# A change to a kernel

A Trainium2 kernel in raw Bass. Each change is traced through the code before it is run; then its result is given, and at the end why.

## The inputs

From the reference program:

~~~python
D_MODEL = 1024
BATCH = 1
SEQ = 256
DEPTH = 2
M_HEADS = 4
M_HEAD_DIM = 256
M_WIDTH = M_HEADS * M_HEAD_DIM
M_CHUNK = 128
CONV_WIDTH = 5
ATT_SLOTS = 8
ATT_HEAD_DIM = 64
ATT_PATTERNS = ((128, 1), (512, 4), (2048, 16))
N_PATTERNS = 3
ATT_HEADS = ATT_SLOTS * N_PATTERNS
ATT_WIDTH = ATT_HEADS * ATT_HEAD_DIM
ATT_OUT = ATT_SLOTS * ATT_HEAD_DIM
D_FF = -(-8 * D_MODEL // (3 * 256)) * 256
DN_ALPHA = (2 * DEPTH) ** 0.25
DN_BETA = (8 * DEPTH) ** -0.25
LN_EPS = 1e-5
NEG = -1e30
IN_SECTIONS = (2 * M_WIDTH, M_WIDTH, M_WIDTH, 4 * M_HEADS, 3 * ATT_WIDTH, 2 * D_MODEL)
N_IN = sum(IN_SECTIONS)
CTX_LEN = 256
GRID_W = 64
N_MIXERS = 4
MLP_HIDDEN = 4 * D_MODEL
N_MOD = 6
NORM_EPS = 1e-6
NEG_INF = -1e30
ATTN_HEADS = 16
ATTN_KV_HEADS = 4
ATTN_GROUP = ATTN_HEADS // ATTN_KV_HEADS
HEAD_DIM = D_MODEL // ATTN_HEADS
WINDOW = 128
ATTN_BLOCK = 128
ROPE_BASE = 10000.0
ROPE_AXIS_DIM = HEAD_DIM // 2
ROPE_FREQS = ROPE_AXIS_DIM // 2
GLA_HEADS = 4
GLA_VAL_DIM = D_MODEL
def setup_inputs(seed=0):
    out = dict(first_inputs(seed))
    for name, value in second_inputs(seed + 1).items():
        if name != "x":
            out[name + "_2"] = value
    return out
def setup_inputs(seed=0):
    import zlib
    import numpy as np
    out = dict(_drawn_inputs(seed))
    spreads = {}
    factors = {'conv_w': 5.326,
     'conv_b': 58.199,
     'gn_w': 8.0,
     'b_ada': 5.21,
     'g_pre_mix_2': 4.575,
     'g_post_mix_2': 6.206,
     'g_pre_mlp_2': 6.005,
     'g_post_mlp_2': 6.824,
     'attn_sink_2': 8.0,
     'gla_gate_bias_2': 3.632,
     'gla_g_norm_2': 40.021}
    for name, (base, spread) in spreads.items():
        noise = np.random.default_rng([zlib.crc32(name.encode()), seed]).standard_normal(out[name].shape)
        drawn = base * np.exp(spread * noise) if base else spread * noise
        out[name] = jnp.asarray(drawn.astype(out[name].dtype))
    for name, factor in factors.items():
        out[name] = (out[name] * factor).astype(out[name].dtype)
    return out
~~~

## The kernel

This version passes the check below. Parts that the changes do not touch are left out, as marked.

~~~python
import concourse.bass as bass
import concourse.mybir as mybir
import numpy as np
from contextlib import ExitStack
F32 = mybir.dt.float32
ALU = mybir.AluOpType
ACT = mybir.ActivationFunctionType
AX = mybir.AxisListType
P = 128
D = 1024
KD = D // P
T = 256
NT = T // P
DEPTH = 2
PW = 512
LN_EPS = 1e-5
# ... lines 17 to 20 left out
M_WIDTH = M_HEADS * M_DIM
# ... lines 22 to 59 left out
    for half in range(2):
# ... lines 61 to 102 left out
def first_constants():
    i = np.arange(P)
    ident = np.eye(P)
# ... lines 106 to 114 left out
    for tt in range(NT):
        rows = tc[tt * P:tt * P + P]
        for g, (win, dil) in enumerate(PATTERNS):
            cols = np.arange(T) if g == 0 else rows
# ... lines 119 to 126 left out
    at, out = 0, {}
# ... lines 128 to 133 left out
M, ARENA = memory([("RING", RING * KH * PW), ("ADAW", ADA_SLOTS * 2 * CK), ("JUNK", CK), ("CROW", 3 * CK),
# ... lines 135 to 142 left out
STAGES = [*(f"layer {l}" for l in range(DEPTH)), "attn", "gla"]
def minis(n):
    return [(h, s) for h in range(M_HEADS) for s, lag in ((3, 5), (2, 4), (1, 3), (0, 1)) if n == 2 * h + lag]
class Progress:
    phase = ""
    def __init__(self, engine, marks):
        self.engine, self.marks, self.count, self.phase_now = engine, marks, 0, ""
    def step(self, name=None):
        self.count += 1
        if name is not None:
            self.marks[Progress.phase, self.engine, name] = self.count
        return 1
    def drained(self, key):
        if key is None:
            return self.step()
        self.marks[Progress.phase, "drainer", key] = self.engine
        return self.step(key + " drained")
    def at(self, name):
        return self.marks.get((Progress.phase, self.engine, name), 1)
    def start(self, phase):
        self.over()
        Progress.phase, self.count, self.phase_now = phase, 0, phase
# ... lines 165 to 167 left out
    def of(self, phase, name):
        return self.marks.get((phase, self.engine, name), 1)
def program(nc, a, out, marks):
    with ExitStack() as ctx:
# ... lines 172 to 175 left out
        pe_of, act_of, dve_of = ({s: sem(f"{e}_done {s}") for s in STAGES} for e in ("pe", "act", "dve"))
# ... lines 177 to 185 left out
        params_in, prev_in = sem("params_in"), sem("prev_in")
        small_in, par2_in = sem("small_in"), sem("par2_in")
        PE, AC, DV = (Progress(n, marks) for n in ("pe", "act", "dve"))
# ... lines 189 to 200 left out
        ident, ones, upper, lower = (cst[:, P * i:P * i + P] for i in range(4))
# ... lines 202 to 206 left out
        colA, colB, colT = (area(M["COLS"] + KD * i, KD) for i in range(3))
        grow = area(M["GROW"], 2, D)
        H = area(M["H"], NT, D)
# ... lines 210 to 216 left out
        stats = area(M["STAT"], 24)
        mv = area(M["STAT"] + 24, NT, 2)
        rstd = area(M["STAT"] + 28, NT)
        UT = area(M["UT"], KD, T)
# ... lines 221 to 225 left out
        VM = area(M["VM"], NT, M_WIDTH)
# ... lines 227 to 231 left out
        SC = [area(M["QK"] + NT * PW * i, NT, PW) for i in range(2)]
# ... lines 233 to 241 left out
        var, newton = area(M["GATE"] + 240, NT), area(M["GATE"] + 242, NT)
# ... lines 243 to 266 left out
        X = area(M2["X"], 4, D)
# ... lines 268 to 323 left out
        def settled(engine, stage):
            engine.wait_ge(pe_of[stage], PE.of(stage, "end"))
            engine.wait_ge(act_of[stage], AC.of(stage, "end"))
            engine.wait_ge(dve_of[stage], DV.of(stage, "end"))
        def norm_places(tag):
            return aux({"attn": G0 + 12288, "gla": G0, "attn mlp": M2["UT2"], "gla mlp": M2["UT2"]}[tag])
        def tile(key):
            return banks[marks.get((Progress.phase, "bank", key), 0)]
        block = ctx.enter_context(nc.Block())
        @block.tensor
        def _(pe):
            st = {"next": 0, "tenant": {}, "held": set(), "panel": 0, "free": 0}
            def open_tile(key):
                b = st["next"]
                while b in st["held"]:
                    b = (b + 1) % 8
                st["next"] = (b + 1) % 8
                if b in st["tenant"]:
                    drained(*st["tenant"][b])
                st["tenant"][b] = key, Progress.phase
                marks[Progress.phase, "bank", key] = b
                return banks[b]
            def mm(out, lhsT, rhs, start=True, stop=True, done=None, t=False):
                if t:
                    ins = nc.tensor.transpose(out, lhsT, rhs)
                else:
                    ins = nc.tensor.matmul(out, lhsT, rhs, start=start, stop=stop)
                if done:
                    ins.then_inc(pe_done, PE.step(done + " full"))
                elif st["free"]:
                    ins.then_inc(panels_free, st["free"])
                    st["free"] = 0
            def panel(k=KD):
                w = []
                for h in range(0, k, KH):
                    n = st["panel"]
                    st["panel"] += 1
                    pe.wait_ge(panel_in[n % RING], 16 * (n // RING + 1))
                    w += [ring[:, n % RING, i, :] for i in range(min(KH, k - h))]
                return w
            def wide():
                n = st["panel"]
                st["panel"] += 1
                pe.wait_ge(panel_in[n % RING], 16 * (n // RING + 1))
                return ring[:, n % RING, :, :].rearrange("p a b -> p (a b)")
            def release(w):
                st["free"] += -(-len(w) // KH)
            def drained(key, stage=None):
                stage = stage or Progress.phase
                who = marks.get((stage, "drainer", key))
                if who == "act":
                    pe.wait_ge(act_of[stage], AC.of(stage, key + " drained"))
                if who == "dve":
                    pe.wait_ge(dve_of[stage], DV.of(stage, key + " drained"))
            def feature_tiles(key, w, n, x, k=KD, cols=0):
                ps = open_tile(key)
                for j in range(2):
                    for i in range(k):
                        mm(ps[:, j * T:j * T + T], w[i][:, cols + (2 * n + j) * P:cols + (2 * n + j + 1) * P], x[:, i, :],
                           start=(i == 0), stop=(i == k - 1), done=key if j == 1 and i == k - 1 else None)
# ... lines 384 to 388 left out
            def transposes(tag):
                for i in range(4):
                    key = f"{tag} {i}"
                    ps = open_tile(key)
# ... lines 393 to 398 stand in the diff
                    pe.wait_ge(dve_of[stage or Progress.phase], DV.of(stage or Progress.phase, "next " + key if stage else key))
                    for j in range(4):
                        col = cols[:, 4 * half + j:4 * half + j + 1]
                        mm(ps[:, j * P:j * P + P], col.to_broadcast([P, P]), ident, done=f"{key} {half}" if j == 3 else None)
            def pe_mini(h, s):
# ... lines 404 to 413 left out
                elif s == 1:
# ... lines 415 to 419 left out
                elif s == 2:
                    pe.wait_ge(act_done, AC.at(f"PTT {h} drained"))
                    if h == 0:
                        for n in range(4):
                            pe.wait_ge(act_done, AC.at(f"VM {n} drained"))
                    ps = open_tile(f"HV {h}")
                    for tt in range(NT):
                        for i in range(NT):
                            mm(ps[:, tt * T:tt * T + T], PTm[:, i, tt * P:tt * P + P], VM[:, i, h * M_DIM:(h + 1) * M_DIM],
                               start=(i == 0), stop=(i == 1), done=f"HV {h}" if tt and i else None)
                else:
                    pe.wait_ge(dve_done, DV.at(f"hn {h}"))
                    ps = open_tile(f"HT {h}")
                    for j in range(4):
                        mm(ps[:, j * P:j * P + P], hn[:, j % 2, (j // 2) * P:(j // 2) * P + P], ident, t=True,
                           done=f"HT {h}" if j == 3 else None)
            pe.sem_inc(panels_free, RING)
            pe.wait_ge(cst_in, 16)
            for l in range(DEPTH):
                PE.start(f"layer {l}")
# ... lines 440 to 471 stand in the diff
                for tt in range(NT):
                    for i in range(KD):
                        mm(ps[:, tt * 16:tt * 16 + 16], UT[:, i, tt * P:tt * P + P], w_gate[:, i, :],
                           start=(i == 0), stop=(i == KD - 1), done="G" if tt == 1 and i == KD - 1 else None)
                for p in range(4):
                    w = panel()
                    for n in range(2):
                        feature_tiles(f"QK {2 * p + n}", w, n, UT)
# ... lines 480 to 489 left out
                    release(w)
# ... lines 491 to 507 left out
                def scores(u):
# ... lines 509 to 511 left out
                    for tt in range(NT):
                        keys = [f"SC {2 * u + e} {tt}" for e in range(2)]
                        tiles = [open_tile(k) for k in keys]
# ... lines 515 to 578 left out
                for p in range(2):
                    for name in ("GA", "GB", "WA", "WB")[2 * (p == 0):]:
                        w = panel(A_OUT // P if name == "WB" else KD)
# ... lines 582 to 586 left out
                        for n in range(2):
                            x, k = {"WA": (SIG, KD), "WB": (OAT, A_OUT // P)}.get(name, (UT, KD))
                            feature_tiles(f"{name} {2 * p + n}", w, n, x, k)
                        release(w)
                pe.wait_ge(dve_done, DV.at("mix 3"))
                for p in range(2):
                    w = panel()
# ... lines 594 to 605 stand in the diff
                        w3 = w3 or panel()
                        feature_tiles(f"W3 {j}", w3, n, UT)
                        j += 1
                    release(w1 + w3)
                gate_row("g2", adac[:, 5, :])
                for p in range(2):
                    keys = [f"W2 {p} {tt}" for tt in range(NT)]
                    tiles = [open_tile(k) for k in keys]
                    for kg in range(3):
                        kn = min(KD, FFT - KD * kg)
                        w = panel(kn)
                        if kg == 0 and p == 0:
                            pe.wait_ge(dve_done, DV.at("W3 10 drained"))
                        for tt in range(NT):
                            for i in range(kn):
                                k = KD * kg + i
                                mm(tiles[tt][:, :PW], GT[:, k, tt * P:tt * P + P], w[i], start=(k == 0),
                                   stop=(k == FFT - 1), done=keys[tt] if k == FFT - 1 else None)
                        release(w)
                    if p == 0 and l == DEPTH - 1:
                        for j in range(4):
# ... lines 627 to 629 left out
                            for i in range(4):
                                ft, tt = 2 * j + i // 2, i % 2
                                mm(ps[:, i * P:i * P + P], ctx_early[:, tt, ft * P:ft * P + P], dgc[:, tt, :],
                                   done=key if i == 3 else None)
            def normed_transposes(tag, dg, tiles_):
                per = 4 // tiles_
                for j in range(KD // per):
                    key = f"{tag} {j}"
                    ps = open_tile(key)
                    for e in range(per):
                        for tt in range(tiles_):
                            pe.wait_ge(dve_done, DV.at(f"dg {tag} {tt}"))
                            ft = per * j + e
# ... lines 643 to 650 left out
            def mlp(tag, tiles_, extra):
                wide = tiles_ * P
# ... lines 653 to 668 left out
                for p in range(2):
                    keys = [f"{tag} out {p} {tt}" for tt in range(tiles_)]
                    tiles = [open_tile(k) for k in keys]
# ... lines 672 to 691 left out
                ps = open_tile("V" + key)
# ... lines 693 to 701 left out
            for tt in range(NT):
                pe.wait_ge(dve_done, DV.at(f"dg X {tt}"))
                for h in range(2):
                    key = f"X {tt} {h}"
                    ps = open_tile(key)
                    for e in range(4):
                        ft = 4 * h + e
# ... lines 709 to 740 left out
            def scores(t):
                pe.wait_ge(dve_done, DV.at(f"rope {t}"))
                for tt in range(2):
                    keys = [f"SL {t} {e} {tt}" for e in range(2)]
                    tiles = [open_tile(k) for k in keys]
# ... lines 746 to 748 left out
                keys = [f"SX {t} {e}" for e in range(2)]
                tiles = [open_tile(k) for k in keys]
# ... lines 751 to 951 left out
        def _(act):
            def func(out, x, f, **kw):
                return nc.scalar.activation(out, x, f, **kw)
            def drain(key, out, f=ACT.Copy):
                return nc.scalar.activation(out, tile(key)[:, :out.free_size()], f)
            def modulated(tag, i):
                act.wait_ge(pe_done, PE.at(f"{tag} {i} full"))
                ps = tile(f"{tag} {i}")
                for j in range(2):
                    ft = 2 * i + j
                    func(UT[:, ft, :], ps[:, j * T:j * T + T], ACT.Identity, scale=colA[:, ft:ft + 1],
                        bias=colB[:, ft:ft + 1]).then_inc(
                        act_done, AC.drained(f"{tag} {i}" if j else None))
            def gate_row(key, x):
                for half in range(2):
                    act.wait_ge(pe_done, PE.at(f"{key} {half} full"))
                    drain(f"{key} {half}", grow[:, x, PW * half:PW * half + PW]).then_inc(
                        act_done, AC.drained(f"{key} {half}"))
            def context_root(tt):
# ... lines 971 to 973 left out
                func(roots[:, 1, 2 + tt:3 + tt], xsq[:, 2 + tt:3 + tt], ACT.Sqrt, scale=1.0 / D, bias=RMS_EPS).then_inc(
                    act_done, AC.step(f"C x root {tt}"))
            def context_modulated(j):
                act.wait_ge(pe_done, PE.at(f"C {j} full"))
                ps = tile(f"C {j}")
                for e in range(2):
                    ft = 2 * j + e
                    func(UT2[:, ft, T:], ps[:, e * T:e * T + T], ACT.Identity, scale=colX[:, 1, ft:ft + 1],
                        bias=adacx[:, 0, ft:ft + 1]).then_inc(act_done, AC.drained(f"C {j}" if e else None))
# ... lines 983 to 988 stand in the diff
            def act_mini(h, s):
                if s == 0:
                    act.wait_ge(dve_done, DV.at(f"negmax {h}"))
                    for j in range(4):
                        func(Am[:, j // 2, j % 2, :], Am[:, j // 2, j % 2, :], ACT.Exp, bias=small[:, 1, j:j + 1]).then_inc(
                            act_done, AC.step())
                    func(small[:, 3, :], small[:, 2, :], ACT.Exp, scale=-1.0).then_inc(act_done, AC.step(f"exp {h}"))
                elif s == 1:
# ... lines 997 to 1001 left out
                elif s == 2:
                    root(f"head {h}")
            def layer_params(l):
                act.dma_start(area(par, NPAR), a["params"][l]).then_inc(params_in, 16)
                if l:
                    act.dma_start(rows[:, :, :].rearrange("p a b -> p (a b)"),
                                  a["ln_prev"][l].partition_broadcast(P)).then_inc(prev_in, 16)
            layer_params(0)
            for l in range(DEPTH):
# ... lines 1011 to 1018 stand in the diff
                    root("x")
                    for i in range(1, 4):
                        act.wait_ge(pe_done, PE.at(f"T {i} full"))
                        drain(f"T {i}", UT[:, 2 * i:2 * i + 2, :].rearrange("p a b -> p (a b)")).then_inc(
                            act_done, AC.drained(f"T {i}"))
# ... lines 1024 to 1032 stand in the diff
                        drain(f"O {nj}", SIG[:, 2 * nj:2 * nj + 2, :].rearrange("p a b -> p (a b)"), ACT.Sigmoid).then_inc(
                            act_done, AC.drained(f"O {nj}"))
                    else:
                        n = nj - 4
                        if n == 0 and l:
                            act.wait_ge(dve_done, DV.at("h T"))
                        act.wait_ge(pe_done, PE.at(f"VM {n} full"))
                        drain(f"VM {n}", VM[:, n % 2, PW * (n // 2):PW * (n // 2) + PW]).then_inc(
                            act_done, AC.drained(f"VM {n}"))
# ... lines 1042 to 1046 left out
                func(gw[:, 1, :], gw[:, 0, :], ACT.Exp, scale=-1.0).then_inc(act_done, AC.step())
                act.wait_ge(act_done, AC.count)
                func(gw[:, 2, :], gw[:, 1, :], ACT.Ln, bias=1.0).then_inc(act_done, AC.step("softplus"))
# ... lines 1050 to 1074 left out
                def exponentials_of(u):
                    for n in (2 * u, 2 * u + 1):
                        act.wait_ge(dve_done, DV.at(f"slot negmax {n}"))
                        for tt in range(NT):
                            func(SC[n % 2][:, tt, :], SC[n % 2][:, tt, :], ACT.Exp, scale=A_DIM ** -0.5,
                                bias=att[:, n % 2, 1, tt:tt + 1], accum_out=att[:, n % 2, 2, tt:tt + 1]).then_inc(
# ... lines 1081 to 1119 left out
                values(2)
                opened(1, 1)
                turned(3)
                values(3)
                for b in range(2):
# ... lines 1125 to 1137 stand in the diff
                    act.dma_start(area(par2, NP2), a["gate_ranks"]).then_inc(par2_in, 16)
                for j in range(FFT // 2):
                    if j >= 4:
                        act.wait_ge(dve_done, DV.at(f"W3 {j - 4} drained"))
                    act.wait_ge(pe_done, PE.at(f"W1 {j} full"))
                    drain(f"W1 {j}", sg[:, j % 4, :], ACT.Silu).then_inc(act_done, AC.drained(f"W1 {j}"))
                gate_row("g2", 1)
                if l == DEPTH - 1:
                    act.wait_ge(dve_done, DV.at("W3 10 drained"))
                    act.wait_ge(params_in, 16 + 32 * DEPTH)
                    for tt in range(NT):
                        context_root(tt)
# ... lines 1150 to 1159 stand in the diff
                act.wait_ge(pe_done, PE.at(f"{tag} {half} {tt} full"))
                ps = tile(f"{tag} {half} {tt}")
                act.wait_ge(act_done, AC.count)
                func(norm_places(at)[3][:, :PW], ps[:, :PW], ACT.Square, accum_out=ssq[:, half, tt:tt + 1]).then_inc(
                    act_done, AC.step())
            def x_root(tag, at, tt):
# ... lines 1166 to 1169 left out
                func(roots[:, 1, tt:tt + 1], xsq[:, tt:tt + 1], ACT.Sqrt, scale=1.0 / D, bias=RMS_EPS).then_inc(
                    act_done, AC.step(f"{tag} x root {tt}"))
            def norm_roots(tag, at, tiles_, after):
# ... lines 1173 to 1175 left out
                func(aux1[:, :tiles_], ssq[:, 0, :tiles_], ACT.Identity, scale=1.0 / D, bias=RMS_EPS).then_inc(act_done, AC.step())
                for tt in range(tiles_):
                    squares(tag, at, tt, 1)
                    act.wait_ge(act_done, AC.count)
                    func(roots[:, 0, tt:tt + 1], ssq[:, 1, tt:tt + 1], ACT.Sqrt, scale=1.0 / D, bias=aux1[:, tt:tt + 1]).then_inc(
# ... lines 1181 to 1184 left out
            def modulated2(tag, j, tiles_, sec):
                act.wait_ge(pe_done, PE.at(f"{tag} {j} full"))
                ps = tile(f"{tag} {j}")
                if tiles_ == 4:
                    for x, sh in ((0, adac), (1, adacx)):
                        func(UT2[:, j, x * T:x * T + T], ps[:, x * T:x * T + T], ACT.Identity, scale=colX[:, x, j:j + 1],
                            bias=sh[:, sec, j:j + 1]).then_inc(
                            act_done, AC.drained(f"{tag} {j}" if x else None))
                else:
                    for e in range(2):
                        ft = 2 * j + e
                        func(UT2[:, ft, :T], ps[:, e * T:e * T + T], ACT.Identity, scale=colX[:, 0, ft:ft + 1],
                            bias=adac[:, sec, ft:ft + 1]).then_inc(
# ... lines 1198 to 1219 left out
            for tt, h in ((0, 0), (0, 1), (1, 0)):
                act.wait_ge(pe_done, PE.at(f"X {tt} {h} full"))
                ps = tile(f"X {tt} {h}")
                for e in range(4):
                    ft = 4 * h + e
                    func(UT2[:, ft, tt * P:tt * P + P], ps[:, e * P:e * P + P], ACT.Identity, scale=colX[:, 0, ft:ft + 1],
                        bias=adac[:, 0, ft:ft + 1]).then_inc(act_done, AC.drained(f"X {tt} {h}" if e == 3 else None))
# ... lines 1227 to 1250 left out
            def context_exps(t, e):
# ... lines 1252 to 1256 left out
                for tt in range(2):
                    func(con[:, tt, :], ps[:, tt * T:tt * T + T], ACT.Exp, scale=HD ** -0.5,
                        bias=st_[:, 1, 2 + tt:3 + tt], accum_out=st_[:, 2, 2 + tt:3 + tt]).then_inc(
# ... lines 1260 to 1390 left out
        def _(dve):
            V = nc.vector
            st = {"ada": 0}
            def tt_(out, x, y, op):
                return V.tensor_tensor(out, x, y, op)
            def ts(out, x, s1, s2, op0, op1=None):
                return V.tensor_scalar(out, x, s1, s2, op0, op1) if op1 is not None else V.tensor_scalar(out, x, s1, None, op0)
# ... lines 1398 to 1417 left out
            def columns(tag, sec, at=None):
                c = slice(0, KD) if at is None else slice(2 * at, 2 * at + 2)
                g = ln_cols[:, 0 if tag == "T" else 2, c]
                b = ln_cols[:, 1 if tag == "T" else 3, c]
                dve.wait_ge(dve_done, DV.count)
                ts(colT[:, c], adac[:, sec + 1, c], 1.0, None, ALU.add).then_inc(dve_done, DV.step())
                dve.wait_ge(dve_done, DV.count)
                tt_(colA[:, c], colT[:, c], g, ALU.mult).then_inc(dve_done, DV.step())
                tt_(colB[:, c], colT[:, c], b, ALU.mult).then_inc(dve_done, DV.step())
                dve.wait_ge(dve_done, DV.count)
                tt_(colB[:, c], colB[:, c], adac[:, sec, c], ALU.add).then_inc(
                    dve_done, DV.step(f"cols {tag}" if at is None else f"cols {tag} {at}"))
            def modulated(tag, i):
                dve.wait_ge(pe_done, PE.at(f"{tag} {i} full"))
                ps = tile(f"{tag} {i}")
                for j in range(2):
                    ft = 2 * i + j
# ... lines 1435 to 1441 stand in the diff
                for tt in range(NT):
                    tt_(H[:, tt, :], H[:, tt, :], rows[:, 1, :], ALU.add).then_inc(
                        dve_done, DV.step(f"h {tag}" if tt else None))
            def moments(tt):
                for half in range(2):
                    o = 12 * tt + 6 * half
                    V.bn_stats(stats[:, o:o + 6], H[:, tt, PW * half:PW * half + PW]).then_inc(dve_done, DV.step())
            def reciprocal_root(r, root, v, t):
                V.reciprocal(r, root).then_inc(dve_done, DV.step())
                dve.wait_ge(dve_done, DV.count)
                tt_(t, r, r, ALU.mult).then_inc(dve_done, DV.step())
                dve.wait_ge(dve_done, DV.count)
# ... lines 1454 to 1459 stand in the diff
                    V.bn_aggr(mv[:, tt, :], stats[:, 12 * tt:12 * tt + 12]).then_inc(
                        dve_done, DV.step(name + " moments" if tt else None))
                dve.wait_ge(dve_done, DV.count)
                ts(var, mv[:, :, 1], LN_EPS, None, ALU.add).then_inc(dve_done, DV.step())
                dve.wait_ge(act_done, AC.at(name + " root"))
                dve.wait_ge(dve_done, DV.count)
                reciprocal_root(rstd[:, :], rstd[:, :], var, newton)
                dve.wait_ge(dve_done, DV.count)
                for tt in range(NT):
                    ts(H[:, tt, :], H[:, tt, :], mv[:, tt, 0:1], rstd[:, tt:tt + 1], ALU.subtract, ALU.mult).then_inc(
                        dve_done, DV.step(name if tt else None))
            def residual(key, tt, half, g):
                n = 2 * half + tt
# ... lines 1473 to 1476 left out
                tt_(lnt[:, n % 2, :], ps[:, :], grow[:, g, PW * half:PW * half + PW], ALU.mult).then_inc(
# ... lines 1478 to 1480 left out
                stt(x, x, ALPHA, lnt[:, n % 2, :], ALU.mult, ALU.add).then_inc(dve_done, DV.step())
                dve.wait_ge(dve_done, DV.count)
                V.bn_stats(stats[:, 12 * tt + 6 * half:12 * tt + 6 * half + 6], x).then_inc(dve_done, DV.step())
# ... lines 1484 to 1574 left out
            def normalise_affine(name, tt):
                c = slice(tt, tt + 1)
                dve.wait_ge(dve_done, DV.count)
                V.bn_aggr(mv[:, tt, :], stats[:, 12 * tt:12 * tt + 12]).then_inc(dve_done, DV.step(f"{name} moments {tt}"))
                dve.wait_ge(dve_done, DV.count)
                ts(var[:, c], mv[:, tt, 1:2], LN_EPS, None, ALU.add).then_inc(dve_done, DV.step())
                if tt == 0:
                    dve.wait_ge(prev_in, 16 * DEPTH)
                stt(H[:, tt, :], H[:, tt, :], mv[:, tt, 0:1], rows[:, 0, :], ALU.subtract, ALU.mult).then_inc(
                    dve_done, DV.step())
                dve.wait_ge(act_done, AC.at(f"{name} root {tt}"))
                dve.wait_ge(dve_done, DV.count)
                reciprocal_root(rstd[:, c], rstd[:, c], var[:, c], newton[:, c])
                dve.wait_ge(dve_done, DV.count)
                stt(H[:, tt, :], H[:, tt, :], rstd[:, c], rows[:, 1, :], ALU.mult, ALU.add).then_inc(
                    dve_done, DV.step(f"x {tt}"))
            def gate(key):
                marks[Progress.phase, "dve", key] = DV.count
            dve.sem_inc(ada_free, ADA_SLOTS)
            def ada_turn(q, conds, cols=(0, 1)):
                n = st["ada"]
                st["ada"] += cols[-1] == 1
                ada(q, n, conds, cols)
            for l in range(DEPTH):
# ... lines 1599 to 1606 stand in the diff
                    tt_(crow[:, 0, :D], crow[:, 0, :D], csig[0], ALU.mult).then_inc(dve_done, DV.step())
                    dve.wait_ge(x_in, 16)
                    for tt in range(NT):
                        moments(tt)
                    normalise("x")
                    for i in range(4):
# ... lines 1613 to 1618 left out
                        if i == 0:
                            dve.wait_ge(params_in, 16)
                        columns("T", 0, i)
                        if i:
                            dve.wait_ge(act_done, AC.at(f"T {i} drained"))
                            dve.wait_ge(dve_done, DV.count)
                            for ft in (2 * i, 2 * i + 1):
# ... lines 1626 to 1637 stand in the diff
                    ada_turn(q, [("ada", 0)])
                    if q == 11:
                        gate("g1")
                turns = turns[ADA_EARLY[l]:]
                dve.wait_ge(pe_done, PE.at("G full"))
                ps = tile("G")
                for tt in range(NT):
                    tt_(gz[:, tt, :], ps[:, tt * 16:tt * 16 + 16], bg_row, ALU.add).then_inc(
# ... lines 1646 to 1650 left out
                stt(gw[:, 3, :], z, 0.0, gw[:, 2, :], ALU.min, ALU.subtract).then_inc(dve_done, DV.step("lf"))
                for n in range(8):
# ... lines 1653 to 1658 left out
                    for j in range(2):
                        ts(cb[j], ps[:, j * T:j * T + T], w[j][:, 2:3], conv_b[:, 2 * n + j:2 * n + j + 1], ALU.mult,
                            ALU.add).then_inc(
# ... lines 1662 to 1692 left out
                for u in range(SLOTS // 2):
                    for n in (2 * u, 2 * u + 1):
# ... lines 1695 to 1705 left out
                        ts(att[:, n % 2, 1, :], att[:, n % 2, 0, :], -A_DIM ** -0.5, None, ALU.mult).then_inc(
                            dve_done, DV.step(f"slot negmax {n}"))
                    for n in (2 * u, 2 * u + 1):
                        dve.wait_ge(act_done, AC.at(f"slot exp {n}"))
                        V.reciprocal(att[:, n % 2, 3, :], att[:, n % 2, 2, :]).then_inc(dve_done, DV.step())
                        dve.wait_ge(dve_done, DV.count)
                        for tt in range(NT):
                            ts(SC[n % 2][:, tt, :], SC[n % 2][:, tt, :], att[:, n % 2, 3, tt:tt + 1], None, ALU.mult).then_inc(
                                dve_done, DV.step(f"probs {n}" if tt else None))
                for p in range(2):
# ... lines 1716 to 1722 left out
                    for n in range(2):
                        j = 2 * p + n
                        dve.wait_ge(pe_done, PE.at(f"WB {j} full"))
                        ps = tile(f"WB {j}")
                        dve.wait_ge(act_done, AC.at(f"GB {j} drained"))
                        x = MIX[:, 2 * j:2 * j + 2, :].rearrange("p a b -> p (a b)")
                        tt_(sg[:, 2 * n + 1, :], ps[:, :], sg[:, 2 * n + 1, :], ALU.mult).then_inc(
# ... lines 1730 to 1743 stand in the diff
                    dve.wait_ge(pe_done, PE.at(f"W3 {j} full"))
                    ps = tile(f"W3 {j}")
                    dve.wait_ge(act_done, AC.at(f"W1 {j} drained"))
                    tt_(GT[:, 2 * j:2 * j + 2, :].rearrange("p a b -> p (a b)"), ps[:, :], sg[:, j % 4, :], ALU.mult).then_inc(
                        dve_done, DV.drained(f"W3 {j}"))
# ... lines 1749 to 1752 left out
                    for q in {3: (0,), 4: (1,), 5: (2,), 6: (3,), 7: (4,), 8: (5,), 9: (6,), 10: (7,)}.get(j, ()):
                        ada_turn(q, [("next", 0)] if l + 1 < DEPTH else [("next", 1), ("nextx", 2)])
                if l == DEPTH - 1:
# ... lines 1756 to 1758 left out
                    diagonal("C", dgc, xsq[:, 2:4], roots[:, 1, 2:4], rst[:, 1, 2:4], 0, 2)
                    marks[Progress.phase, "dve", "dg C"] = DV.count
                    for q in range(8, 16):
                        ada_turn(q, [("ada", 1), ("adax", 2)])
# ... lines 1763 to 1776 stand in the diff
                if tiles_ == 4:
                    for x, sh in ((0, adac), (1, adacx)):
                        ts(UT2[:, j, x * T:x * T + T], ps[:, x * T:x * T + T], colX[:, x, j:j + 1], sh[:, sec, j:j + 1],
                            ALU.mult, ALU.add).then_inc(
                            dve_done, DV.drained(f"{tag} {j}" if x else None))
                else:
                    for e in range(2):
                        ft = 2 * j + e
                        ts(UT2[:, ft, :T], ps[:, e * T:e * T + T], colX[:, 0, ft:ft + 1], adac[:, sec, ft:ft + 1], ALU.mult,
                            ALU.add).then_inc(
                            dve_done, DV.drained(f"{tag} {j}" if e else None))
            def post(tag, at, tiles_, rows_used, rows_sem, n, after=None, dg=None):
# ... lines 1789 to 1793 left out
                for tt in range(tiles_):
                    dve.wait_ge(act_done, AC.at(f"{tag} root {tt}"))
                    dve.wait_ge(dve_done, DV.count)
                    stt(mean_sq[:, 0:1], ssq[:, 1, tt:tt + 1], 1.0 / D, aux1[:, tt:tt + 1], ALU.mult, ALU.add).then_inc(
# ... lines 1798 to 1820 left out
            for e in range(4):
                ft = 4 + e
# ... lines 1823 to 2038 left out
def host_layout(inputs):
    def tiles(v):
# ... lines 2041 to 2090 left out
def kernel(**inputs):
# ... lines 2092 to 2094 left out
    marks = {}
# ... lines 2096 to 2102 left out
~~~

## The check

Each version is built for the chip and then run in the instruction-level simulator with its race detector on. The run must end, and the outputs must be finite and agree with the reference within bounds. A version can fail by a data race, a semaphore race, a deadlock, NaN or inf, wrong values, a read of memory that it has not written, or a refusal by the build. The simulator fills memory that was never written with NaN and refuses most reads of bytes that still belong to an earlier tile. The race detector takes semaphore waits and drains, with what follows from them, as order. Queue order serves between TensorE's matmuls and transposes, except in the row-tile case below; on another engine it does not order a compute instruction's write after an earlier compute instruction's read, whatever the distance. It also counts as data races, when nothing orders them, two engines on one PSUM bank and 32-partition quadrant, reads included; two matmuls from different row tiles of one tiling mode into one bank and quadrant; and two Pool instructions in which different Q7 cores both read or both write the same 16 partitions, the cores being counted from each operand's start partition. A wait on an engine's compute instruction covers its earlier compute instructions. Most reads of SBUF or PSUM bytes last written under another tensor's name are refused, padding included.

## Change 1, to the kernel above

~~~diff
--- before.py
+++ after.py
@@ -393,6 +393,25 @@
                     for j in range(4):
                         ft, tt = 2 * i + j // 2, j % 2
                         mm(ps[:, j * P:j * P + P], H[:, tt, ft * P:ft * P + P], ident, t=True, done=key if j == 3 else None)
+            def tile_transposes(tag, tt):
+                for h in range(2):
+                    key = f"{tag} {tt} {h}"
+                    ps = open_tile(key)
+                    for e in range(4):
+                        ft = 4 * h + e
+                        mm(ps[:, e * P:e * P + P], H[:, tt, ft * P:ft * P + P], ident, t=True, done=key if e == 3 else None)
+            def half_tiles(keys, ws, n, tt, tiles):
+                for key, w in zip(keys, ws):
+                    if tt == 0:
+                        tiles[key] = open_tile(key)
+                    ps = tiles[key]
+                    for j in range(2):
+                        for i in range(KD):
+                            if i % 4 == 0 and j == 0:
+                                drained(f"U {tt} {i // 4}")
+                            mm(ps[:, j * T + tt * P:j * T + tt * P + P], w[i][:, (2 * n + j) * P:(2 * n + j + 1) * P],
+                               UT[:, i, tt * P:tt * P + P], start=(i == 0), stop=(i == KD - 1),
+                               done=key if tt and j == 1 and i == KD - 1 else None)
             def gate_row(key, cols, stage=None):
                 for half in range(2):
                     ps = open_tile(f"{key} {half}")
@@ -440,32 +459,49 @@
                 stage = f"layer {l}"
                 pe_done, act_done, dve_done = pe_of[stage], act_of[stage], dve_of[stage]
                 if l:
-                    settled(pe, f"layer {l - 1}")
+                    pe.wait_ge(dve_of[f"layer {l - 1}"], DV.of(f"layer {l - 1}", "ln2 0"))
+                    tile_transposes("T", 0)
+                o_keys, v_keys = [f"O {i}" for i in range(4)], [f"VM {i}" for i in range(4)]
+                tiles, wides = {}, {}
+                def values_of(k, n):
+                    if k == 0:
+                        tiles[v_keys[n]] = open_tile(v_keys[n])
+                    tt = n % 2
+                    mm(tiles[v_keys[n]][:, :], UT[:, k, tt * P:tt * P + P], wides[k][:, PW * (n // 2):PW * (n // 2) + PW],
+                       start=(k == 0), stop=(k == KD - 1), done=v_keys[n] if k == KD - 1 else None)
                 if l == 0:
                     pe.wait_ge(dve_done, DV.at("x"))
-                transposes("T")
-                o_keys, v_keys = [f"O {i}" for i in range(4)], [f"VM {i}" for i in range(4)]
-                tiles = []
+                    transposes("T")
+                else:
+                    for k in range(4):
+                        wides[k] = wide()
+                        if k == 0:
+                            drained("T 0 0")
+                        for n in (0, 2):
+                            values_of(k, n)
+                    pe.wait_ge(dve_of[f"layer {l - 1}"], DV.of(f"layer {l - 1}", "ln2 1"))
+                    tile_transposes("T", 1)
                 for k in range(KD):
-                    w = wide()
-                    if k % 2 == 0 and (l or k == 0):
-                        drained(f"T {k // 2}")
-                    elif k % 2 == 0:
+                    if k not in wides:
+                        wides[k] = wide()
+                    if l and k % 4 == 0:
+                        drained(f"T 1 {k // 4}")
+                        drained(f"T 0 {k // 4}")
+                    elif l == 0 and k == 0:
+                        drained("T 0")
+                    elif l == 0 and k % 2 == 0:
                         pe.wait_ge(dve_done, DV.at(f"mod {k // 2}"))
                     for n in range(4):
                         if k == 0:
-                            tiles.append(open_tile(o_keys[n]))
+                            tiles[o_keys[n]] = open_tile(o_keys[n])
                         for j in range(2):
                             c = M_WIDTH + (2 * n + j) * P
-                            mm(tiles[n][:, j * T:j * T + T], w[:, c:c + P], UT[:, k, :], start=(k == 0 and j == 0),
-                               stop=(k == KD - 1 and j == 1),
+                            mm(tiles[o_keys[n]][:, j * T:j * T + T], wides[k][:, c:c + P], UT[:, k, :],
+                               start=(k == 0 and j == 0), stop=(k == KD - 1 and j == 1),
                                done=o_keys[n] if j and k == KD - 1 else None)
                     for n in range(4):
-                        if k == 0:
-                            tiles.append(open_tile(v_keys[n]))
-                        tt = n % 2
-                        mm(tiles[4 + n][:, :], UT[:, k, tt * P:tt * P + P], w[:, PW * (n // 2):PW * (n // 2) + PW],
-                           start=(k == 0), stop=(k == KD - 1), done=v_keys[n] if k == KD - 1 else None)
+                        if l == 0 or k >= 4 or n % 2:
+                            values_of(k, n)
                     st["free"] += 1
                 ps = open_tile("G")
                 pe.wait_ge(params_in, l * 32 + 16)
@@ -594,12 +630,18 @@
                     for tt in range(NT):
                         token_tile(f"WO {p} {tt}", w, tt, MIX)
                     release(w)
-                pe.wait_ge(dve_done, DV.at("ln1"))
-                transposes("U")
-                for i in range(4):
-                    drained(f"U {i}")
-                j = 0
-                for p in range(6):
+                pe.wait_ge(dve_done, DV.at("ln1 0"))
+                tile_transposes("U", 0)
+                w1, w3, tiles = panel(), panel(), {}
+                half_tiles(("W1 0", "W3 0"), (w1, w3), 0, 0, tiles)
+                pe.wait_ge(dve_done, DV.at("ln1 1"))
+                tile_transposes("U", 1)
+                half_tiles(("W1 0", "W3 0"), (w1, w3), 0, 1, tiles)
+                feature_tiles("W1 1", w1, 1, UT)
+                feature_tiles("W3 1", w3, 1, UT)
+                release(w1 + w3)
+                j = 2
+                for p in range(1, 6):
                     w1, w3 = panel(), None
                     for n in range(2 if p < 5 else 1):
                         feature_tiles(f"W1 {j}", w1, n, UT)
@@ -983,6 +1025,14 @@
             def root_of(name, tt):
                 act.wait_ge(dve_done, DV.at(f"{name} moments {tt}"))
                 func(rstd[:, tt:tt + 1], mv[:, tt, 1:2], ACT.Sqrt, bias=LN_EPS).then_inc(act_done, AC.step(f"{name} root {tt}"))
+            def tile_modulated(tag, tt, hs):
+                for h in hs:
+                    act.wait_ge(pe_done, PE.at(f"{tag} {tt} {h} full"))
+                    ps = tile(f"{tag} {tt} {h}")
+                    for e in range(4):
+                        ft = 4 * h + e
+                        func(UT[:, ft, tt * P:tt * P + P], ps[:, e * P:e * P + P], ACT.Identity, scale=colA[:, ft:ft + 1],
+                            bias=colB[:, ft:ft + 1]).then_inc(act_done, AC.drained(f"{tag} {tt} {h}" if e == 3 else None))
             def root(name):
                 act.wait_ge(dve_done, DV.at(name + " moments"))
                 func(rstd[:, :], mv[:, :, 1], ACT.Sqrt, bias=LN_EPS).then_inc(act_done, AC.step(name + " root"))
@@ -1011,8 +1061,6 @@
                 AC.start(f"layer {l}")
                 stage = f"layer {l}"
                 pe_done, act_done, dve_done = pe_of[stage], act_of[stage], dve_of[stage]
-                if l:
-                    settled(act, f"layer {l - 1}")
                 if l == 0:
                     act.wait_ge(c_in[0], 16)
                     func(csig[0], crow[:, 0, :D], ACT.Sigmoid).then_inc(act_done, AC.step("sigmoid 0"))
@@ -1024,9 +1072,10 @@
                     act.wait_ge(dve_done, DV.at("cols T 0"))
                     modulated("T", 0)
                 else:
-                    act.wait_ge(dve_done, DV.at("cols T"))
-                    for i in (0, 2):
-                        modulated("T", i)
+                    act.wait_ge(dve_of[f"layer {l - 1}"], DV.of(f"layer {l - 1}", "cols T"))
+                    tile_modulated("T", 0, (0, 1))
+                    act.wait_ge(dve_of[f"layer {l - 1}"], DV.of(f"layer {l - 1}", "ln2 1"))
+                    tile_modulated("T", 1, (0,))
                 for nj in range(8):
                     if nj < 4:
                         act.wait_ge(pe_done, PE.at(f"O {nj} full"))
@@ -1125,13 +1174,14 @@
                     for n in range(2, 4):
                         act.wait_ge(dve_done, DV.at(f"mix {n - 2}"))
                         opened(b, n)
-                root("ln1")
+                root_of("ln1", 0)
                 act.wait_ge(dve_done, DV.at("cols U"))
-                for i in (0, 2):
-                    modulated("U", i)
+                tile_modulated("U", 0, (0, 1))
+                root_of("ln1", 1)
+                tile_modulated("U", 1, (0,))
                 act.wait_ge(dve_done, DV.at("h U"))
                 layer_params(l + 1)
-                act.wait_ge(dve_done, DV.at("ln1"))
+                act.wait_ge(dve_done, DV.at("ln1 1"))
                 act.dma_start(ctx_early, a["ctx"].rearrange("(t p) n -> p t n", p=P)).then_inc(params_in, 16)
                 if l == DEPTH - 1:
                     act.dma_start(area(M["CST"] + 2 * P, NC2), a["consts_attn"]).then_inc(par2_in, 16)
@@ -1150,10 +1200,8 @@
                     act.wait_ge(dve_done, DV.at("colX X"))
                     for j in range(4):
                         context_modulated(j)
-                    for tt in range(NT):
-                        root_of("ln2", tt)
-                else:
-                    root("ln2")
+                for tt in range(NT):
+                    root_of("ln2", tt)
             def flat(x):
                 return x.rearrange("p a b -> p (a b)")
             def squares(tag, at, tt, half):
@@ -1435,7 +1483,7 @@
                     ts(UT[:, ft, :], ps[:, j * T:j * T + T], colA[:, ft:ft + 1], colB[:, ft:ft + 1], ALU.mult, ALU.add).then_inc(
                         dve_done, DV.drained(f"{tag} {i}" if j else None))
             def affine(tag):
-                dve.wait_ge(pe_done, PE.at(f"{tag} 3 full"))
+                dve.wait_ge(pe_done, PE.at(f"{tag} 1 1 full"))
                 for tt in range(NT):
                     tt_(H[:, tt, :], H[:, tt, :], rows[:, 0, :], ALU.mult).then_inc(dve_done, DV.step())
                 dve.wait_ge(dve_done, DV.count)
@@ -1454,6 +1502,26 @@
                 stt(t, t, -0.5, v, ALU.mult, ALU.mult).then_inc(dve_done, DV.step())
                 dve.wait_ge(dve_done, DV.count)
                 stt(r, t, 1.5, r, ALU.add, ALU.mult).then_inc(dve_done, DV.step())
+            def normalise_tile(name, tt):
+                c = slice(tt, tt + 1)
+                dve.wait_ge(dve_done, DV.count)
+                V.bn_aggr(mv[:, tt, :], stats[:, 12 * tt:12 * tt + 12]).then_inc(dve_done, DV.step(f"{name} moments {tt}"))
+                dve.wait_ge(dve_done, DV.count)
+                ts(var[:, c], mv[:, tt, 1:2], LN_EPS, None, ALU.add).then_inc(dve_done, DV.step())
+                dve.wait_ge(act_done, AC.at(f"{name} root {tt}"))
+                dve.wait_ge(dve_done, DV.count)
+                reciprocal_root(rstd[:, c], rstd[:, c], var[:, c], newton[:, c])
+                dve.wait_ge(dve_done, DV.count)
+                ts(H[:, tt, :], H[:, tt, :], mv[:, tt, 0:1], rstd[:, c], ALU.subtract, ALU.mult).then_inc(
+                    dve_done, DV.step(f"{name} {tt}"))
+            def tile_modulated(tag, tt, hs):
+                for h in hs:
+                    dve.wait_ge(pe_done, PE.at(f"{tag} {tt} {h} full"))
+                    ps = tile(f"{tag} {tt} {h}")
+                    for e in range(4):
+                        ft = 4 * h + e
+                        ts(UT[:, ft, tt * P:tt * P + P], ps[:, e * P:e * P + P], colA[:, ft:ft + 1], colB[:, ft:ft + 1],
+                           ALU.mult, ALU.add).then_inc(dve_done, DV.drained(f"{tag} {tt} {h}" if e == 3 else None))
             def normalise(name):
                 dve.wait_ge(dve_done, DV.count)
                 for tt in range(NT):
@@ -1599,8 +1667,6 @@
                 DV.start(f"layer {l}")
                 stage = f"layer {l}"
                 pe_done, act_done, dve_done = pe_of[stage], act_of[stage], dve_of[stage]
-                if l:
-                    settled(dve, f"layer {l - 1}")
                 turns = list(ADA_LATER)
                 if l == 0:
                     dve.wait_ge(act_done, AC.at("sigmoid 0"))
@@ -1626,12 +1692,7 @@
                                 ts(UT[:, ft, :], UT[:, ft, :], colA[:, ft:ft + 1], colB[:, ft:ft + 1], ALU.mult,
                                    ALU.add).then_inc(dve_done, DV.step(f"mod {i}"))
                 else:
-                    dve.wait_ge(params_in, l * 32 + 16)
-                    columns("T", 0)
-                    for i in (1, 3):
-                        if i == 1:
-                            dve.wait_ge(dve_done, DV.count)
-                        modulated("T", i)
+                    tile_modulated("T", 1, (1,))
                     dve.wait_ge(prev_in, l * 16)
                     affine("T")
                 for q in turns[:ADA_EARLY[l]]:
@@ -1730,14 +1791,13 @@
                             dve_done, DV.drained(f"WB {j}"))
                         dve.wait_ge(dve_done, DV.count)
                         tt_(x, x, sg[:, 2 * n + 1, :], ALU.add).then_inc(dve_done, DV.step(f"mix {j}"))
+                columns("U", 3)
                 for half in range(2):
                     for tt in range(NT):
                         residual(f"WO {half} {tt}", tt, half, 0)
-                normalise("ln1")
-                columns("U", 3)
-                dve.wait_ge(dve_done, DV.count)
-                for i in (1, 3):
-                    modulated("U", i)
+                        if half:
+                            normalise_tile("ln1", tt)
+                tile_modulated("U", 1, (1,))
                 dve.wait_ge(rows2_in, 16 * (l + 1))
                 affine("U")
                 for j in range(FFT // 2):
@@ -1763,14 +1823,15 @@
                         if q == 11:
                             gate("next g1")
                             gate("next g1x")
+                if l < DEPTH - 1:
+                    dve.wait_ge(params_in, l * 32 + 48)
+                    columns("T", 0)
                 dve.wait_ge(act_done, AC.at("g2 1 drained"))
                 for half in range(2):
                     for tt in range(NT):
                         residual(f"W2 {half} {tt}", tt, half, 1)
-                        if half and l == DEPTH - 1:
-                            normalise_affine("ln2", tt)
-                if l < DEPTH - 1:
-                    normalise("ln2")
+                        if half:
+                            (normalise_affine if l == DEPTH - 1 else normalise_tile)("ln2", tt)
             def modulated2(tag, j, tiles_, sec):
                 dve.wait_ge(pe_done, PE.at(f"{tag} {j} full"))
                 ps = tile(f"{tag} {j}")
~~~

### Trace

1. Hunks in order.
- PE `tile_transposes` (two banks per token tile, reads `H`) and `half_tiles` (W1/W3 banks, half the token columns).
- PE layer start: `settled` goes and `ln2 0`/`ln2 1` waits on layer 0's DVE semaphore come in. T tiles are opened per token tile, and VM 0 and VM 2 are started early through `values_of` and `wides`.
- PE after WO: `ln1 0`, `ln1 1`, U tiles, and the first W1/W3 pair through `half_tiles`.
- ACT `tile_modulated`; ACT `settled` removed; T drained after `cols T` and `ln2 1`; `root_of` for ln1 and ln2, writing columns of `rstd`.
- DVE `affine` waits on `1 1 full`; `normalise_tile` and `tile_modulated` are added; `settled` is removed; `columns("U", 3)` moves ahead of the residuals; `columns("T", 0)` moves to the end of layer 0.

2. `half_tiles` in layer 0. U opens run U 0 0, U 0 1, W1 0, W3 0, U 1 0, U 1 1: six consecutive slots. Then W1 1 and W3 1 take slots 6 and 7. No live accumulator is met again within eight. For W1 0 at tt=0 the columns are 0-127 (j=0) and 256-383 (j=1); at tt=1 they are 128-255 and 384-511. Could a later `start` spoil an earlier sum? The Trainium skill's PSUM page says `first_mm` clears bits of the bank and not data, and each eight-matmul group finishes before the next starts in that bank, so the sums stand. `done` comes only at tt=1, j=1, i=7, so no drainer enters early.

3. UT in that block. `drained(f"U {tt} {i // 4}")` at i=0 and i=4 with j=0 waits for ACT on 0 0, 0 1 and 1 0, and for DVE on 1 1. Reads therefore follow the writes, and `feature_tiles("W1 1")` comes behind all four. ACT's waits: `cols U` precedes the residuals on DVE, so it is met before `ln1 0`. `root_of("ln1", 0)` needs `ln1 moments 0`, produced after WO 1 0. No circle forms: PE finishes all WO tiles before it waits for `ln1 0`. ACT then takes U 0, root 1 and U 1 0, and DVE reaches U 1 1 after `ln1 1`. Closed.

4. `columns("T", 0)` in layer 0 waits for `l * 32 + 48` = 48 on `params_in`. The increments are 16 from `layer_params(0)`, 16 from `layer_params(1)` and 16 from `ctx_early`: 48. Its writes to `colA` come after the DVE wait for `g2 1 drained`, which ACT issues after its U activations, so the old readers are finished.

5. Removed `settled`. ACT's last layer 0 work is `root_of("ln2", 1)`, which DVE waits for in `normalise_tile("ln2", 1)`. DVE also waits for W2 1 1 full in the residual path, whose wait line is left out. PE and ACT wait for `ln2 1`, DVE's last layer 0 step, before touching token tile 1. For token tile 0, PE waits for `ln2 0` and reads only `H[:, 0, ...]`. ACT's writes to `UT[:, ft, 0:128]` follow `T 0 0 full`, which is behind PE's layer 0 reads. DVE in layer 1 waits for `T 1 1 full`, itself behind `ln2 1`, so its `colA` reads are ordered. No fault appears here.

6. PSUM banks at the start of layer 1. `open_tile` takes `st["next"]`, passes only banks in `held`, advances by one modulo 8, and first waits for the drainer of the bank's last tenant. Call the first bank b. With nothing held the order on PE is:
- T 0 0 → b, T 0 1 → b+1 (`tile_transposes("T", 0)`).
- the k=0 trip of `for k in range(4)`, `for n in (0, 2)`: VM 0 → b+2, VM 2 → b+3; trips 1 to 3 open nothing.
- `tile_transposes("T", 1)`: T 1 0 → b+4, T 1 1 → b+5.
- main loop k=0: O 0 → b+6, O 1 → b+7, O 2 → b+8 = b, O 3 → b+1.
- then `if l == 0 or k >= 4 or n % 2: values_of(k, n)`: n=1 calls `open_tile("VM 1")` with next = b+10 = b+2.

7. What happens at b+2? Its tenant is `VM 0`, set when that key opened in this same phase. O 2 on b meets T 0 0, and O 3 on b+1 meets T 0 1; ACT drains both, so those pass. For VM 1, `drained("VM 0", "layer 1")` issues `pe.wait_ge(act_of[stage], AC.of(stage, "VM 0 drained"))`, because ACT's `AC.drained(f"VM {n}")` names it the drainer.

8. Can ACT reach that count? ACT's loop is `for nj in range(8)`: it first waits for `O 0 full`, which PE gives only at `done=o_keys[n] if j and k == KD - 1`, that is k=7. VM 0 is also full only at k=7: `done=v_keys[n] if k == KD - 1`. PE stands at k=0, with VM 0 having received k=0..3 only. PE waits for ACT, and ACT waits for a later PE instruction. DVE cannot break it: its layer 1 work drains T 1 1 and runs `affine`, and never gives `VM 0 drained`.

9. Could `held` rescue this? Lines that fill it may be left out, but eight accumulators (O 0-3, VM 0-3) are live at once and there are eight banks. Any bank held by something else would leave seven, and still no placement. Holding VM 0 and VM 2 themselves would need a line in the printed block; `values_of` has none. Layer 0 does not show the trouble: T takes b..b+3, O takes b+4..b+7 and VM takes b..b+3, all drained T banks.

10. Weighing. Steps 2 to 5 find order or closed counts for the new layer 0 overlap and the layer boundary. Steps 6 to 8 give a circular wait on every schedule at k=0 of layer 1's combined loop, before any output is written. The forecast is that the run stops there with PE and ACT waiting on each other.

Verdict before the run: it deadlocks (chance of passing: 3 in 100).

### Result

The version deadlocked.

~~~text
DeadlockException: Deadlock detected!
simulate(): machine quiescent with 56 timeline(s) still parked — deadlock:
  core 0 I-11331: parked on SemWait { wait: SyncWait { sync_type: semaphore, id: 121, ant_name: Some("panels_free"), wait_mode: sem_ge_imm, wait_value: Some(96), wait_reg: None }, receive_overhead_ns: 0 }
  core 0 I-11756: parked on SemWait { wait: SyncWait { sync_type: semaphore, id: 132, ant_name: Some("ada_free"), wait_mode: sem_ge_imm, wait_value: Some(35), wait_reg: None }, receive_overhead_ns: 8 }
  core 0 I-1919: parked on SemWait { wait: SyncWait { sync_type: semaphore, id: 105, ant_name: Some("act_done layer 1"), wait_mode: sem_ge_imm, wait_value: Some(17), wait_reg: None }, receive_overhead_ns: 29 }
[cut]
~~~

## Trying a fix

Steps 6 to 8 found it. I-1919, parked on `act_done layer 1` at 17, is VM 1's wait for `VM 0 drained`: twelve T activations, four O drains, then VM 0. `panels_free` 96 and `ada_free` 35 belong to other lines; the message is cut. VM 1 must skip live banks.

~~~diff
--- before.py
+++ after.py
@@ -482,4 +482,5 @@
                     pe.wait_ge(dve_of[f"layer {l - 1}"], DV.of(f"layer {l - 1}", "ln2 1"))
                     tile_transposes("T", 1)
+                    st["held"] |= {marks[stage, "bank", v_keys[n]] for n in (0, 2)}
                 for k in range(KD):
                     if k not in wides:
@@ -504,4 +505,5 @@
                             values_of(k, n)
                     st["free"] += 1
+                st["held"] -= {marks[stage, "bank", v_keys[n]] for n in (0, 2)}
                 ps = open_tile("G")
                 pe.wait_ge(params_in, l * 32 + 16)
~~~

O 0 to O 3 keep b+6, b+7, b and b+1. VM 1 and VM 3 now skip the held b+2 and b+3 and take b+4 and b+5, whose T 1 tenants drain without further PE work. After release G reaches O 0's bank, as before the change. The hold ends before later tiles open. The remaining risk is a race in layer 1, hidden so far, from the removed `settled` calls or from a left-out wait on a renamed mark. Chance of passing: 80 in 100.

The patched version passed the check.

The run confirms that skipping the two live banks ends the cycle and that the race the forecast feared does not appear in the check; the patched version was not run on a chip. The patch cures the fault and keeps the early VM 0 and VM 2. It moves one wait forward: VM 3 now waits at k=0 for `T 1 1 drained`, which UT reads need only at k=4. In layer 0 the new subtraction removes banks never held.

## Why change 1 failed

The rule, from `open_tile`: a rotating open must not reach a bank whose accumulator finishes only in later work of the same engine, because the wait for the drainer then stands in front of that work. A chip would hang too (not run): the wait is unsatisfiable. In the original kernel all T tiles were opened before the eight accumulators, so none of their opens reached another of the eight: O 0 to O 3 took the four banks after the T banks, and VM 0 to VM 3 took the T banks, whose drains need no later PE work.

The trace in hindsight. Steps 6 to 8 decided it and hold.

Step 4 is false in its order: "Its writes to `colA` come after the DVE wait for `g2 1 drained`". The diff puts `columns("T", 0)` before that wait. The ACT readers of U are covered instead by DVE's earlier `dve.wait_ge(act_done, AC.at(f"W1 {j} drained"))`, which ACT reaches after its U activations, so no fault follows.

Step 5 rested on a left-out wait in `residual`, and step 9 allowed for left-out lines that fill `held`. The result settles the doubt of step 9: nothing held VM 0's bank. The run of the patched version shows no fault in the code that steps 2 to 5 cover.

To carry over. When a change opens an accumulator earlier than its neighbours on a rotating bank allocator, count the opens until the rotation returns to its bank, and check that its drain does not need later work of the same engine.
